# A change to a kernel

A Trainium2 kernel in Tile. Each change is traced through the code before it is run; then its result is given, and at the end why.

## The inputs

From the reference program:

~~~python
D_MODEL = 1024
BATCH = 1
SEQ = 256
DEPTH = 2
N_MIXERS = 2
SB_HEADS = 16
SB_HEAD_DIM = D_MODEL // SB_HEADS
Q_BLOCK = 128
RET_HEADS = 8
RET_QK_DIM = D_MODEL // RET_HEADS
RET_V_DIM = 2 * RET_QK_DIM
RET_CHUNK = 128
ROPE_BASE = 10000.0
N_EXPERTS = 16
N_GROUPS = 4
EXPERTS_PER_GROUP = N_EXPERTS // N_GROUPS
TOP_K = 2
D_EXPERT = D_MODEL // 2
N_SB = (DEPTH + 1) // 2
N_RET = DEPTH // 2
DEEPNORM_ALPHA = (2 * DEPTH) ** 0.25
DEEPNORM_BETA = (8 * DEPTH) ** -0.25
LN_EPS = 1e-5
kernel_name = "hybrid_stickbreak_retention_groupmoe"
_drawn_inputs = setup_inputs
def setup_inputs(seed: int = 0) -> dict:
    key = jax.random.key(seed)
    ks = jax.random.split(key, 20)
    D, F = D_MODEL, D_EXPERT
    nrm = jax.random.normal
    x = nrm(ks[0], (BATCH, SEQ, D), jnp.float32)
    c = nrm(ks[1], (BATCH, D), jnp.float32)
    positions = jnp.broadcast_to(jnp.arange(SEQ, dtype=jnp.int32)[None, :], (BATCH, SEQ))
    ada_w = nrm(ks[2], (DEPTH, 2, D, 3 * D), jnp.float32) * (0.5 * D ** -0.5)
    ada_b = nrm(ks[3], (DEPTH, 2, 3 * D), jnp.float32) * 0.02
    ln_g = 1.0 + 0.02 * nrm(ks[4], (DEPTH, 2, D), jnp.float32)
    ln_b = 0.02 * nrm(ks[5], (DEPTH, 2, D), jnp.float32)
    sb_col = jnp.concatenate([jnp.ones((2 * D,), jnp.float32), jnp.full((D,), DEEPNORM_BETA, jnp.float32)])
    sb_w_in = nrm(ks[6], (N_SB, D, 3 * D), jnp.float32) * (D ** -0.5) * sb_col
    sb_w_out = nrm(ks[7], (N_SB, D, D), jnp.float32) * (D ** -0.5) * DEEPNORM_BETA
    ret_col = jnp.concatenate([jnp.ones((2 * D,), jnp.float32), jnp.full((2 * D,), DEEPNORM_BETA, jnp.float32),
                               jnp.ones((2 * D,), jnp.float32)])
    ret_w_in = nrm(ks[8], (N_RET, D, 6 * D), jnp.float32) * (D ** -0.5) * ret_col
    ret_gn_g = 1.0 + 0.02 * nrm(ks[9], (N_RET, 2 * D), jnp.float32)
    ret_w_out = nrm(ks[10], (N_RET, 2 * D, D), jnp.float32) * ((2 * D) ** -0.5) * DEEPNORM_BETA
    router_w = nrm(ks[11], (D, N_EXPERTS), jnp.float32) * (D ** -0.5)
    router_b = nrm(ks[12], (N_EXPERTS,), jnp.float32) * 0.01
    moe_w_gate = nrm(ks[13], (DEPTH, N_EXPERTS, D, F), jnp.float32) * (D ** -0.5)
    moe_w_up = nrm(ks[14], (DEPTH, N_EXPERTS, D, F), jnp.float32) * (D ** -0.5) * DEEPNORM_BETA
    moe_w_down = nrm(ks[15], (DEPTH, N_EXPERTS, F, D), jnp.float32) * (F ** -0.5) * DEEPNORM_BETA
    return {"x": x, "c": c, "positions": positions, "ada_w": ada_w, "ada_b": ada_b,
            "ln_g": ln_g, "ln_b": ln_b, "sb_w_in": sb_w_in, "sb_w_out": sb_w_out,
            "ret_w_in": ret_w_in, "ret_gn_g": ret_gn_g, "ret_w_out": ret_w_out,
            "router_w": router_w, "router_b": router_b, "moe_w_gate": moe_w_gate,
            "moe_w_up": moe_w_up, "moe_w_down": moe_w_down}
def setup_inputs(seed=0):
    import zlib
    import numpy as np
    out = dict(_drawn_inputs(seed))
    spreads = {}
    factors = {'ret_gn_g': 20.059, 'router_b': 3.995}
    for name, (base, spread) in spreads.items():
        noise = np.random.default_rng([zlib.crc32(name.encode()), seed]).standard_normal(out[name].shape)
        drawn = base * np.exp(spread * noise) if base else spread * noise
        out[name] = __import__('jax').numpy.asarray(drawn.astype(out[name].dtype))
    for name, factor in factors.items():
        out[name] = (out[name] * factor).astype(out[name].dtype)
    return out
~~~

## The kernel

This version passes the check below.

~~~python
import math
from contextlib import ExitStack
import numpy as np
import concourse.bass as bass
import concourse.tile as tile
from concourse import mybir
from concourse._compat import with_exitstack
F32 = mybir.dt.float32
F32R = mybir.dt.float32r
BF16 = mybir.dt.bfloat16
I32 = mybir.dt.int32
AF = mybir.ActivationFunctionType
OP = mybir.AluOpType
AX = mybir.AxisListType
PSUM = bass.MemoryType.PSUM
TCARGS = {"schedule_with_timeline_sim": True}
P = 128
D = 1024
S = 256
NB = S // P
NK = D // P
DEPTH = 2
RH = 8
NE = 16
NG = 4
CAP = 64
ALPHA = (2 * DEPTH) ** 0.25
EPS = 1e-5
RQK = 128
BIG = 1e30
SLOTS = 9
STICK = {"wp": (4, 1024), "opu": (2, 512), "hB": (2, 2048), "E": (2, 512), "aux": (1, 640), "sb": (5, 768),
         "k4": (4, 1024), "qz": (2, 2048), "hA": (2, 2048), "wx": (1, 2048)}
RETEN = {"wp": (4, 1024), "opu": (2, 512), "hA": (2, 2048), "E": (2, 512), "og": (2, 1024), "hB": (2, 2048),
         "sg": (2, 1024), "v": (2, 1024), "rat": (4, 384), "rq": (1, 1024), "rk": (1, 1024), "ro1": (3, 512),
         "ro2": (2, 512)}
SPARSE = {"xn": (2, 1024), "xg": (3, 1024), "t2": (6, 512), "oneh": (2, 256), "pc": (1, 256), "pt": (2, 256),
          "wx": (9, 2048)}
BANKS = {"STICK": {"ps": 3, "po": 1, "pz": 1, "px": 1}, "RETEN": {"ps": 4, "po": 2, "pz": 1}, "SPARSE": {"ps": 8}}
def _const_arrays():
    i = np.arange(P)
    eye = np.eye(P, dtype=np.float32)
    negtri = np.where(i[:, None] >= i[None, :], -1.0, 0.0).astype(np.float32)
    strict = (i[:, None] < i[None, :]).astype(np.float32)
    incl = (i[:, None] <= i[None, :]).astype(np.float32)
    iota = np.broadcast_to(np.arange(1, CAP + 1, dtype=np.float32), (P, CAP))
    w4 = np.broadcast_to(np.arange(NG, 0, -1, dtype=np.float32), (P, NG))
    low = np.broadcast_to((np.arange(4)[None, :] < np.arange(4)[:, None]).astype(np.float32).reshape(1, 16), (P, 16))
    lg = np.log(1.0 - np.exp2(-5.0 - np.arange(RH, dtype=np.float64)))
    gp = np.exp(i[:, None] * lg)
    gm = np.exp(-i[:, None] * lg) * RQK ** -0.5
    gmx = np.exp((P - i[:, None]) * lg) * RQK ** -0.5
    invf = 1.0 / (np.float32(10000.0) ** (np.arange(0, RQK, 2, dtype=np.float32) / np.float32(RQK)))
    invf = np.broadcast_to(invf.astype(np.float32), (P, RQK // 2))
    hide = np.where(strict > 0, 0.0, -BIG).astype(np.float32)
    causal = np.concatenate([hide, np.zeros((P, P), np.float32), hide], 1)
    parts = {"eye": eye, "ones": np.ones((P, P)), "strict": strict, "incl": incl, "iota": iota, "low": low, "w4": w4,
             "gp": gp, "gp2": gp * gp, "gm": gm, "gmx": gmx, "invf": invf,
             "negtri": negtri, "mones": -np.ones((P, P)), "causal": causal}
    off, o = {}, 0
    for n, a in parts.items():
        off[n] = (o, o + a.shape[1])
        o += a.shape[1]
    return np.ascontiguousarray(np.concatenate([np.asarray(a, np.float32) for a in parts.values()], 1)), off
_CONST, _OFF = _const_arrays()
_KEPT = _OFF["negtri"][0]
@with_exitstack
def tile_trunk(ctx, tc, x, c, positions, ada_w, ada_b, ln_g, ln_b, sb_w_in, sb_w_out, ret_w_in, ret_gn_g,
               ret_w_out, router_w, router_b, moe_w_gate, moe_w_up, moe_w_down, const, out, mark=None):
    nc = tc.nc
    V, A, T, G, SY = nc.vector, nc.scalar, nc.tensor, nc.gpsimd, nc.sync
    mark = mark or (lambda s: None)
    cp = ctx.enter_context(tc.tile_pool(name="cp", bufs=1))
    wp = ctx.enter_context(tc.tile_pool(name="wp", bufs=SLOTS))
    mp = ctx.enter_context(tc.tile_pool(name="mp", bufs=2))
    state = {"n": 0}
    def nm(s):
        state["n"] += 1
        return f"{s}{state['n']}"
    def ps(shape=(P, 512), tag="ps"):
        return state["psum"].tile(list(shape), F32, tag=tag, name=nm(tag), bufs=state["banks"][tag])
    TAGS = {"hh": "hA", "hl": "hA", "oh": "hB", "ol": "hB", "wh": "wp", "wl": "wp", "kT": "k4", "v4": "k4",
            "hm": "opu", "rows": "sb", "cpad": "sb", "hT": "xg", "sphT": "xg", "hidT": "t2", "mosg": "t2", "moy": "t2", "moyh": "t2", "moyl": "t2",
            "dy": "t2", "spu": "t2"}
    def phase(name):
        leave()
        state["bufs"], state["banks"], state["name"] = globals()[name], BANKS[name], name
        state["open"] = [tc.tile_pool(name=nm("ph"), bufs=1, reuse_waits="tile"),
                         tc.tile_pool(name=nm("pp"), bufs=1, space=PSUM, reuse_waits="tile")]
        state["cur"], state["psum"] = [p.__enter__() for p in state["open"]]
        state["ring"] = ["w"] * SLOTS + ["wx"] * state["bufs"].get("wx", (0, 0))[0]
        state["at"] = 0
        for tag, (bufs, n) in state["bufs"].items():
            for _ in range(bufs):
                state["cur"].tile([P, n], F32, tag=tag, name=nm("lay"), bufs=bufs)
    def leave():
        for p in reversed(state.get("open", [])):
            p.__exit__(None, None, None)
        state["open"] = []
    def big(shape, name, dt=F32):
        tag = TAGS.get(name, name)
        return state["cur"].tile(list(shape), dt, tag=tag, name=nm(name), bufs=state["bufs"][tag][0])
    def tmp(shape, tag, bufs=2, dt=F32):
        return mp.tile(list(shape), dt, tag=tag, name=nm(tag), bufs=bufs)
    def keep(shape, name, dt=F32):
        return cp.tile(list(shape), dt, tag=name, name=name)
    def load(src):
        tag = state["ring"][state["at"] % len(state["ring"])]
        state["at"] += 1
        if tag == "wx":
            t = big([P, 4, 512], "wx")
        else:
            t = wp.tile([P, 4, 512], F32, tag="w", name=nm("w"))
        SY.dma_start(t, src.rearrange("(k p) f -> p k f", p=P))
        return t
    phase("STICK")
    xrows = x[0].rearrange("(b p) d -> p b d", p=P)
    outrows = out[0].rearrange("(b p) d -> p b d", p=P)
    con = keep([P, _KEPT], "con")
    SY.dma_start(con[:, 0:2 * P], const[:, 0:2 * P])
    C = {n: con[:, a:b] for n, (a, b) in _OFF.items() if b <= _KEPT}
    ident, ones = C["eye"], C["ones"]
    crow = tmp([8, P], "crow", 1)
    SY.dma_start(crow, c[0].rearrange("(k p) -> k p", p=P))
    rows = big([P, 2, P], "rows")
    SY.dma_start(rows[0:96, 0, :], ada_b.rearrange("l s (k p) -> (l s k) p", p=P))
    colp = ps()
    T.transpose(colp[:, 0:8], crow, ident[0:8, 0:8])
    cact = keep([P, NK], "cact")
    A.activation(cact, colp[:, 0:8], AF.Silu)
    cpad = big([P, NK, 32], "cpad")
    G.memset(cpad, 0.0)
    V.tensor_copy(cpad[:, :, 0:1], cact.unsqueeze(2))
    posi = keep([P, NB], "posi", I32)
    wr = keep([P, NK, NE], "wr")
    rb = keep([P, NE], "rb")
    counts = keep([P, 2, P], "counts", BF16)
    col = keep([P, 176], "col")
    def vectors():
        SY.dma_start(rows[0:32, 1, :], ln_g.rearrange("l s (k p) -> (l s k) p", p=P))
        SY.dma_start(rows[32:64, 1, :], ln_b.rearrange("l s (k p) -> (l s k) p", p=P))
        SY.dma_start(rows[64:80, 1, :], ret_gn_g[0].rearrange("(k p) -> k p", p=P))
        cq = ps()
        T.transpose(cq[:, 0:96], rows[0:96, 0, :], ident[0:96, 0:96])
        T.transpose(cq[:, 96:176], rows[0:80, 1, :], ident[0:80, 0:80])
        V.tensor_copy(col, cq[:, 0:176])
        SY.dma_start(con[:, 2 * P:_KEPT], const[:, 2 * P:_KEPT])
        SY.dma_start(posi, positions[0].rearrange("(b p) -> p b", p=P))
        SY.dma_start(wr, router_w.rearrange("(k p) e -> p k e", p=P))
        SY.dma_start(rb, router_b.rearrange("(o e) -> o e", o=1).to_broadcast([P, NE]))
        V.tensor_copy(counts[:, 0, :], C["strict"])
        V.tensor_copy(counts[:, 1, :], ones)
    def gcol(i):
        return col[:, 96 + 8 * i:104 + 8 * i]
    def bcol(i):
        return col[:, 128 + 8 * i:136 + 8 * i]
    def row_ps(cols):
        pt = ps()
        for q in range(4):
            T.matmul(pt[:, q * P:(q + 1) * P], cols[:, q:q + 1].to_broadcast([P, P]), ident,
                     start=(q == 0), stop=(q == 3))
        return pt
    trig = keep([P, 3, NB, 64], "trig")
    def rotary_tables():
        posf = tmp([P, NB], "posf", 1)
        V.tensor_copy(posf, posi)
        ang, nrev, r = [tmp([P, 64], f"ang{q}", 1) for q in range(3)]
        for b in range(NB):
            V.tensor_scalar(ang, C["invf"], posf[:, b:b + 1], None, op0=OP.mult)
            for w, sh in ((0, 0.25), (2, 0.0)):
                V.tensor_scalar(nrev, ang, 1.0 / (2.0 * math.pi), sh, op0=OP.mult, op1=OP.add)
                V.tensor_scalar(nrev, nrev, 12582912.0, None, op0=OP.add)
                V.tensor_scalar(nrev, nrev, -12582912.0, None, op0=OP.add)
                c1, c2 = 6.25, 17.0 / 512.0
                c3 = 2.0 * math.pi - c1 - c2
                V.scalar_tensor_tensor(r, nrev, -c1, ang, op0=OP.mult, op1=OP.add)
                V.scalar_tensor_tensor(r, nrev, -c2, r, op0=OP.mult, op1=OP.add)
                V.scalar_tensor_tensor(r, nrev, -c3, r, op0=OP.mult, op1=OP.add)
                if sh:
                    V.tensor_scalar(r, r, math.pi / 2.0, None, op0=OP.add)
                V.tensor_scalar(r, r, 3.1415925, -3.1415925, op0=OP.min, op1=OP.max)
                A.activation(trig[:, w, b, :], r, AF.Sin)
            V.tensor_scalar(trig[:, 1, b, :], trig[:, 2, b, :], -1.0, None, op0=OP.mult)
    sums = {}
    def ada_part(i, j, on_pe):
        l, s = divmod(i, 2)
        if i not in sums:
            sums[i] = tmp([P, 24], "sums", 3)
        e = big([P, 512], "E")
        o = ps() if on_pe else None
        for kt in range(2):
            wt = load(ada_w[l, s, kt * 512:(kt + 1) * 512, j * 512:(j + 1) * 512])
            for kk in range(4):
                k = 4 * kt + kk
                if on_pe:
                    T.matmul(o[32 * kk:32 * kk + 32, :], cpad[:, k, :], wt[:, kk, :], start=(kt == 0), stop=(kt == 1))
                elif k == 0:
                    V.tensor_scalar(e, wt[:, kk, :], cact[:, 0:1], None, op0=OP.mult)
                else:
                    V.scalar_tensor_tensor(e, wt[:, kk, :], cact[:, k:k + 1], e, op0=OP.mult, op1=OP.add)
        if on_pe:
            A.activation(e, o, AF.Copy)
        def rest():
            tp = ps([P, 4, P], "po" if state["name"] == "RETEN" else "ps")
            for q in range(4):
                T.matmul(tp[:, q, :], e[:, q * P:(q + 1) * P], ones, start=(q == 0), stop=(q == 3))
            V.tensor_tensor(sums[i][:, 4 * j:4 * j + 4], tp[:, :, 0],
                            col[:, 24 * i + 4 * j:24 * i + 4 * j + 4], op=OP.add)
            if j >= 2:
                V.tensor_scalar(sums[i][:, 4 * j:4 * j + 4], sums[i][:, 4 * j:4 * j + 4], 1.0, None, op0=OP.add)
        return rest
    def ada_mod(i):
        m2 = sums[i]
        if i == 0:
            return m2[:, 8:16], m2[:, 0:8]
        mod = tmp([P, 16], "mod", 2)
        V.tensor_tensor(mod[:, 8:16], gcol(i - 1), m2[:, 8:16], op=OP.mult)
        V.tensor_tensor(mod[:, 0:8], bcol(i - 1), m2[:, 8:16], op=OP.mult)
        V.tensor_tensor(mod[:, 0:8], mod[:, 0:8], m2[:, 0:8], op=OP.add)
        return mod[:, 8:16], mod[:, 0:8]
    def gate_row(i):
        gate = tmp([P, D], "gate", 1)
        for j in range(2):
            A.activation(gate[:, j * 512:(j + 1) * 512], row_ps(sums[i][:, 16 + 4 * j:20 + 4 * j]), AF.Copy)
        return gate
    todo, late = [], []
    def plan(i, js, on_pe=False):
        todo.extend((i, j, on_pe) for j in js)
    def fill(n=1):
        for _ in range(n):
            while late:
                late.pop(0)()
            if todo:
                late.append(ada_part(*todo.pop(0)))
    def urgent():
        return tc.high_priority(offset=1500)
    def flush():
        while todo or late:
            fill()
    def split_to(hi, lo, src):
        A.activation(hi, src, AF.Copy)
        return V.tensor_tensor(lo, src, hi, op=OP.subtract).ins
    def pieces(src):
        wt = load(src)
        for h in range(2):
            wh = big([P, 2, 512], "wh", F32R)
            wl = big([P, 2, 512], "wl", F32R)
            split_to(wh, wl, wt[:, 2 * h:2 * h + 2, :])
            for kk in range(2):
                yield 2 * h + kk, wh[:, kk, :], wl[:, kk, :]
    def mm3(dst, lh, ll, rh, rl, start, stop):
        T.matmul(dst, lh, rh, start=start, stop=False)
        T.matmul(dst, lh, rl, start=False, stop=False)
        state["mm"] = T.matmul(dst, ll, rh, start=False, stop=stop).ins
    def dense_tok(hh, hl, w, j, skew=False):
        out_ps = [ps() for _ in range(NB)]
        for kt in range(2):
            work = [(4 * kt + kk, wh, wl, b)
                    for kk, wh, wl in pieces(w[kt * 512:(kt + 1) * 512, j * 512:(j + 1) * 512]) for b in range(NB)]
            if skew and kt == 1:
                work.sort(key=lambda t: (t[3], t[0]))
            for k, wh, wl, b in work:
                mm3(out_ps[b], hh[:, k, b * P:(b + 1) * P], hl[:, k, b * P:(b + 1) * P], wh, wl,
                    k == 0, k == NK - 1)
        return out_ps
    def dense_feat(hh, hl, w, j):
        out_ps = [ps([P, 2, S]) for _ in range(2)]
        for kt in range(2):
            for kk, wh, wl in pieces(w[kt * 512:(kt + 1) * 512, j * 512:(j + 1) * 512]):
                k = 4 * kt + kk
                for m in range(4):
                    mm3(out_ps[m // 2][:, m % 2, :], wh[:, m * P:(m + 1) * P], wl[:, m * P:(m + 1) * P],
                        hh[:, k, :], hl[:, k, :], k == 0 and m % 2 == 0, k == NK - 1 and m % 2 == 1)
        return [out_ps[m // 2][:, m % 2, :] for m in range(4)]
    def transposed(src, k2):
        tp = ps([P, 2, S])
        for q in range(2):
            k = 2 * k2 + q
            for b in range(NB):
                T.transpose(tp[:, q, b * P:(b + 1) * P], src[b][:, k * P:(k + 1) * P], ident)
        return tp
    def shaped(dst, src, sc, sh, k):
        if k % 2:
            V.tensor_scalar(dst, src, sc[:, k:k + 1], sh[:, k:k + 1], op0=OP.mult, op1=OP.add)
        else:
            A.activation(dst, src, AF.Identity, scale=sc[:, k:k + 1], bias=sh[:, k:k + 1])
    def modulated(src, sc, sh):
        hh = big([P, NK, S], "hh", F32R)
        hl = big([P, NK, S], "hl", F32R)
        for k2 in range(NK // 2):
            tp = transposed(src, k2)
            h = big([P, 2, S], "hm")
            for q in range(2):
                shaped(h[:, q, :], tp[:, q, :], sc, sh, 2 * k2 + q)
            last = split_to(hh[:, 2 * k2:2 * k2 + 2, :], hl[:, 2 * k2:2 * k2 + 2, :], h)
        return hh, hl, last
    power = keep([P, 4], "power")
    G.memset(power, -0.5)
    def rstd_of(var, n):
        s = tmp([P, n], f"rs{n}")
        v = tmp([P, n], f"rv{n}")
        V.tensor_scalar(v, var, EPS, None, op0=OP.add)
        G.tensor_tensor(s, v, power[:, 0:n], op=OP.pow)
        u = tmp([P, n], f"ru{n}")
        V.tensor_tensor(u, s, s, op=OP.mult)
        V.tensor_tensor(u, u, v, op=OP.mult)
        V.tensor_scalar(u, u, -0.5, 1.5, op0=OP.mult, op1=OP.add)
        V.tensor_tensor(s, s, u, op=OP.mult)
        return s
    res = keep([P, NB, D], "res")
    def stats_tiles():
        return [tmp([P, 2, 6], f"st{b}", 1) for b in range(NB)]
    def accumulate(b, j, add, st):
        js = slice(j * 512, (j + 1) * 512)
        V.tensor_tensor(res[:, b, js], res[:, b, js], add, op=OP.add)
        if st:
            V.bn_stats(st[b][:, j, :], res[:, b, js])
    def moments(st, b):
        mv = tmp([P, 2], "mv")
        V.bn_aggr(mv, st[b])
        return mv[:, 0:1], rstd_of(mv[:, 1:2], 1)
    def norm(i, kind, st):
        mark(f"ln{i}")
        phase(kind)
        xn = []
        for b in range(NB):
            m, r = moments(st, b)
            t = big([P, D], "xn" if kind == "SPARSE" else "v")
            last = V.tensor_scalar(t, res[:, b, :], m, r, op0=OP.subtract, op1=OP.mult)
            xn.append(t)
        return xn, last.ins
    def affine(i, xn):
        for j in range(2):
            js = slice(j * 512, (j + 1) * 512)
            g, o = row_ps(gcol(i)[:, 4 * j:4 * j + 4]), row_ps(bcol(i)[:, 4 * j:4 * j + 4])
            for b in range(NB):
                V.scalar_tensor_tensor(res[:, b, js], xn[b][:, js], ALPHA, g, op0=OP.mult, op1=OP.mult)
                V.scalar_tensor_tensor(res[:, b, js], o, ALPHA, res[:, b, js], op0=OP.mult, op1=OP.add)
    def out_proj(oh, ol, w, gate, j, st):
        js = slice(j * 512, (j + 1) * 512)
        for b, pt in enumerate(dense_tok(oh, ol, w, j, skew=bool(st) and j == 1)):
            u = big([P, 512], "opu")
            V.tensor_tensor(u, pt, gate[:, js], op=OP.mult)
            accumulate(b, j, u, st)
    def stick_in(hh, hl, half, fill):
        w = sb_w_in[0]
        qz = big([P, 8, S], "qz")
        G.memset(qz, 0.0)
        kT = big([P, 4, S], "kT")
        v = big([P, NB, 512], "v4")
        for m, t in enumerate(dense_feat(hh, hl, w, half)):
            A.activation(qz[0:64, 2 * m, :], t[0:64, :], AF.Copy, scale=0.125)
            A.activation(qz[64:128, 2 * m + 1, :], t[64:128, :], AF.Copy, scale=0.125)
        fill()
        for m, t in enumerate(dense_feat(hh, hl, w, 2 + half)):
            V.tensor_copy(kT[:, m, :], t)
        fill()
        for b, t in enumerate(dense_tok(hh, hl, w, 4 + half)):
            V.tensor_copy(v[:, b, :], t)
        fill()
        return qz, kT, v
    def stick_attn(oh, ol, aux, qz, kT, v, half):
        negtri, mones, causal = aux[:, 0:P], aux[:, P:2 * P], aux[:, 2 * P:5 * P]
        if half == 0:
            tc.keep_in_program_order(A.preload_act_table_set("natural_log_exp_and_others"))
        for m in range(4):
            z = ps([P, 2, 512], "pz")
            for q in range(2):
                T.matmul(z[:, q, 0:256], kT[:, m, 0:P], qz[:, 2 * m + q, :], start=True, stop=False)
                T.matmul(z[:, q, 256:384], kT[:, m, P:S], qz[:, 2 * m + q, P:S], start=False, stop=True)
            a = big([P, 2, 384], "sb")
            V.tensor_tensor(a, z[:, :, 0:384], causal.unsqueeze(1).to_broadcast([P, 2, 384]), op=OP.add)
            e = big([P, 2, 384], "sb")
            A.activation(e, a, AF.Abs)
            A.activation(e, e, AF.Exp, scale=-1.0)
            A.activation(e, e, AF.Ln, bias=1.0)
            V.scalar_tensor_tensor(e, a, 0.0, e, op0=OP.max, op1=OP.add)
            sx = ps([P, 2, 512], "px")
            for q in range(2):
                T.matmul(sx[:, q, 0:384], negtri, e[:, q, :], start=True, stop=False)
                T.matmul(sx[:, q, P:2 * P], mones, e[:, q, 256:384], start=False, stop=True)
            V.tensor_tensor(a, a, sx[:, :, 0:384], op=OP.add)
            A.activation(a, a, AF.Exp)
            o = ps([P, S], "po")
            for q in range(2):
                hc = (2 * m + q) * 64
                T.matmul(o[64 * q:64 * q + 64, :], v[:, 0, hc:hc + 64], a[:, q, 0:256], start=True, stop=False)
                T.matmul(o[64 * q:64 * q + 64, P:S], v[:, 1, hc:hc + 64], a[:, q, 256:384], start=False, stop=True)
            k = 4 * half + m
            split_to(oh[:, k, :], ol[:, k, :], o)
    def rotated(pts):
        ts = []
        for b, pt in enumerate(pts):
            t1 = big([P, 8, 64], "ro1")
            t2 = big([P, 4, 2, 64], "ro2")
            V.tensor_tensor(t1, pt.rearrange("p (h d) -> p h d", d=64),
                            trig[:, 0, b, :].unsqueeze(1).to_broadcast([P, 8, 64]), op=OP.mult)
            p4 = pt.rearrange("p (h u d) -> p h u d", u=2, d=64)
            for u in range(2):
                V.tensor_tensor(t2[:, :, u, :], p4[:, :, 1 - u, :],
                                trig[:, 1 + u, b, :].unsqueeze(1).to_broadcast([P, 4, 64]), op=OP.mult)
            V.tensor_tensor(t1, t1, t2.rearrange("p h u d -> p (h u) d"), op=OP.add)
            ts.append(t1)
        return ts
    def ret_transposes(name, ts):
        dst = big([P, 4, S], name)
        for b, t in enumerate(ts):
            tp = ps([P, 4, P], "po")
            for h in range(4):
                T.transpose(tp[:, h, :], t.rearrange("p (h u) d -> p h (u d)", u=2)[:, h, :], ident)
            A.activation(dst[:, :, b * P:(b + 1) * P], tp, AF.Copy)
        return dst
    def ret_scores(qT, kT, at, half, hp):
        mask = C["incl"].unsqueeze(1).to_broadcast([P, 2, P])
        z2 = ps([P, 2, 512], "pz")
        for u in range(2):
            h = 2 * hp + u
            gh = 4 * half + h
            z = z2[:, u, :]
            T.matmul(z[:, 0:256], kT[:, h, 0:P], qT[:, h, :], start=True, stop=True)
            T.matmul(z[:, 256:384], kT[:, h, P:S], qT[:, h, P:S], start=True, stop=True)
            t = big([P, 384], "rat")
            zd = z.rearrange("p (u n) -> p u n", n=P)[:, 0:3:2, :]
            td = t.rearrange("p (u n) -> p u n", n=P)[:, 0:3:2, :]
            V.scalar_tensor_tensor(td, zd, C["gm"][:, gh:gh + 1], mask, op0=OP.mult, op1=OP.mult)
            A.activation(t[:, P:2 * P], z[:, P:2 * P], AF.Copy, scale=C["gmx"][:, gh:gh + 1])
            at.append(t)
    def ret_values(at, v, half, b):
        o = ps([P, 4, 256], "pz")
        st = tmp([P, 4, 6], "rst")
        mv = tmp([P, 4, 2], "rmv")
        for h in range(4):
            oh = o[:, h, :]
            vh = [v[h // 2][:, mb, (h % 2) * 256:(h % 2) * 256 + 256] for mb in range(NB)]
            if b == 0:
                T.matmul(oh, at[h][:, 0:P], vh[0], start=True, stop=True)
            else:
                T.matmul(oh, at[h][:, P:2 * P], vh[0], start=True, stop=False)
                T.matmul(oh, at[h][:, 2 * P:3 * P], vh[1], start=False, stop=True)
        for h in range(4):
            V.bn_stats(st[:, h, :], o[:, h, :])
        for h in range(4):
            V.bn_aggr(mv[:, h, :], st[:, h, :])
        vv = tmp([P, 4], "rvv")
        V.tensor_tensor(vv, mv[:, :, 1], C["gp2"][:, 4 * half:4 * half + 4], op=OP.mult)
        r = rstd_of(vv, 4)
        V.tensor_tensor(r, r, C["gp"][:, 4 * half:4 * half + 4], op=OP.mult)
        return o, mv, r
    def ret_gated(o, mv, r, sg, b):
        og = big([P, D], "og")
        for h in range(4):
            s = sg[h // 2][:, b, (h % 2) * 256:(h % 2) * 256 + 256]
            A.activation(s, s, AF.Copy, scale=r[:, h:h + 1])
            V.scalar_tensor_tensor(og[:, h * 256:(h + 1) * 256], o[:, h, :], mv[:, h, 0:1], s,
                                   op0=OP.subtract, op1=OP.mult)
        return og
    def ret_joined(og, half):
        oh = big([P, NK, S], "hh" if half else "oh", F32R)
        ol = big([P, NK, S], "hl" if half else "ol", F32R)
        for k2 in range(NK // 2):
            tp = ps([P, 2, S], "po")
            for q in range(2):
                k = 2 * k2 + q
                for b in range(NB):
                    T.transpose(tp[:, q, b * P:(b + 1) * P], og[b][:, k * P:(k + 1) * P], ident)
            for q in range(2):
                k = 2 * k2 + q
                g = col[:, 160 + 8 * half + k:161 + 8 * half + k]
                A.activation(oh[:, k, :], tp[:, q, :], AF.Copy, scale=g)
                V.scalar_tensor_tensor(ol[:, k, :], tp[:, q, :], g, oh[:, k, :], op0=OP.mult, op1=OP.subtract)
        return oh, ol
    def ret_out(oo, half, gate, j, st):
        out_proj(*oo, ret_w_out[0, half * D:(half + 1) * D, :], gate, j, st)
    def retention(xn, hh, hl, st, last, done):
        w = ret_w_in[0]
        oo, held = [], None
        for half in range(2):
            mark(f"ret{half}")
            with tc.issue_after(last):
                qs = rotated(dense_tok(hh, hl, w, half))
                if half == 0:
                    affine(1, xn)
                else:
                    og.append(ret_gated(*ret_values(at, v, 0, 1), sg, 1))
            with tc.issue_after(done):
                fill()
            ks = rotated(dense_tok(hh, hl, w, 2 + half))
            qT = ret_transposes("rq", qs)
            if half == 1:
                oo.append(ret_joined(og, 0))
            fill()
            v, sg, at, og = [], [], [], []
            for u in range(2):
                t = big([P, NB, 512], "v")
                for b, pt in enumerate(dense_tok(hh, hl, w, 4 + 2 * half + u)):
                    A.activation(t[:, b, :], pt, AF.Copy)
                v.append(t)
                if u == 0:
                    kT = ret_transposes("rk", ks)
                else:
                    ret_scores(qT, kT, at, half, 0)
                    ret_scores(qT, kT, at, half, 1)
                fill()
            for u in range(2):
                t = big([P, NB, 512], "sg")
                for b, pt in enumerate(dense_tok(hh, hl, w, 8 + 2 * half + u)):
                    A.activation(t[:, b, :], pt, AF.Silu)
                sg.append(t)
                if u == 0:
                    first = ret_values(at, v, half, 0)
                else:
                    og.append(ret_gated(*first, sg, 0))
                fill()
        mark("rout")
        gate = gate_row(2)
        with tc.issue_after(state["mm"]):
            og.append(ret_gated(*ret_values(at, v, 1, 1), sg, 1))
            ret_out(oo[0], 0, gate, 0, None)
            fill()
            ret_out(oo[0], 0, gate, 1, None)
            oo.append(ret_joined(og, 1))
            flush()
        for j in range(2):
            ret_out(oo[1], 1, gate, j, st)
    def small(shape, tag, dt=F32):
        return state["cur"].tile(list(shape), dt, tag=tag, name=nm(tag), bufs=1)
    def routing(lp):
        BG = NB * NG
        Lb = small([P, NB, NE], "L")
        V.tensor_tensor(Lb, lp[:, :, 0:NE], rb.unsqueeze(1).to_broadcast([P, NB, NE]), op=OP.add)
        L = Lb.rearrange("p b (g f) -> p (b g) f", f=4)
        Le = L.unsqueeze(3).to_broadcast([P, BG, 4, 4])
        Lj = L.unsqueeze(2).to_broadcast([P, BG, 4, 4])
        def flat(a):
            return a.rearrange("p b g -> p (b g)")
        def by4(a):
            return flat(a).unsqueeze(2).to_broadcast([P, BG, 4])
        def bc(a):
            return a.to_broadcast([P, NB, NG])
        gm = small([P, NB, NG], "gm")
        V.tensor_reduce(flat(gm), L, axis=AX.X, op=OP.max)
        ex = small([P, BG, 4], "ex")
        V.tensor_tensor(ex, L, by4(gm), op=OP.subtract)
        A.activation(ex, ex, AF.Exp)
        mx = small([P, NB, 1], "mx")
        V.tensor_reduce(mx, gm, axis=AX.X, op=OP.max)
        gd = small([P, NB, NG], "gd")
        V.tensor_tensor(gd, gm, bc(mx), op=OP.subtract)
        A.activation(gd, gd, AF.Exp)
        gt = small([P, BG, 4, 4], "rgt")
        V.tensor_tensor(gt, Lj, Le, op=OP.is_gt)
        eq = small([P, BG, 4, 4], "req")
        V.tensor_tensor(eq, Lj, Le, op=OP.is_equal)
        eqf = eq.rearrange("p g e j -> p g (e j)")
        V.tensor_tensor(eqf, eqf, C["low"].unsqueeze(1).to_broadcast([P, BG, 16]), op=OP.mult)
        V.tensor_tensor(gt, gt, eq, op=OP.add)
        top2 = small([P, BG, 4], "top2")
        V.tensor_reduce(top2, gt, axis=AX.X, op=OP.add)
        V.tensor_scalar(top2, top2, 2.0, None, op0=OP.is_lt)
        V.tensor_tensor(ex, ex, top2, op=OP.mult)
        sm = small([P, NB, NG], "sm")
        V.tensor_reduce(flat(sm), ex, axis=AX.X, op=OP.add)
        score = small([P, NB, NG], "score")
        V.tensor_tensor(score, gd, sm, op=OP.mult)
        top = small([P, NB, 1], "top")
        V.tensor_reduce(top, score, axis=AX.X, op=OP.max)
        fe = small([P, NB, NG], "fe")
        V.tensor_tensor(fe, score, bc(top), op=OP.is_equal)
        V.tensor_tensor(fe, fe, C["w4"].unsqueeze(1).to_broadcast([P, NB, NG]), op=OP.mult)
        V.tensor_reduce(top, fe, axis=AX.X, op=OP.max)
        selg = small([P, NB, NG], "selg")
        V.tensor_tensor(selg, fe, bc(top), op=OP.is_equal)
        sel = small([P, NB, NE], "sel", BF16)
        V.tensor_tensor(sel.rearrange("p b (g f) -> p (b g) f", f=4), top2, by4(selg), op=OP.mult)
        cnt = ps([P, NB, NE])
        T.matmul(cnt.rearrange("p b e -> p (b e)"), counts[:, 0, :], sel.rearrange("p b e -> p (b e)"),
                 start=True, stop=False)
        T.matmul(cnt[:, 1, :], counts[:, 1, :], sel[:, 0, :], start=False, stop=True)
        pos = small([P, NB, NE], "pos")
        V.scalar_tensor_tensor(pos, cnt, 1.0, sel, op0=OP.add, op1=OP.mult)
        def rest():
            V.reciprocal(sm, sm)
            V.tensor_tensor(ex, ex, by4(sm), op=OP.mult)
            comb = small([P, NB, NE], "comb")
            V.tensor_tensor(comb.rearrange("p b (g f) -> p (b g) f", f=4), ex, by4(selg), op=OP.mult)
            tot = ps([P, NE])
            for b in range(NB):
                T.matmul(tot, counts[:, 1, :], sel[:, b, :], start=(b == 0), stop=(b == NB - 1))
            most = small([P, 1], "most")
            V.tensor_reduce(most, tot, axis=AX.X, op=OP.max)
            flag = small([P, 1], "flag", I32)
            V.tensor_scalar(flag, most, float(CAP), None, op0=OP.is_gt)
            over = small([P, NB, NE], "over")
            V.scalar_tensor_tensor(over, pos, float(CAP), comb, op0=OP.is_gt, op1=OP.mult)
            return comb, over, flag
        return pos, rest
    def spill(l, xn, sc, sh, over, flag, gate):
        fv = nc.values_load(flag[0:1, 0:1], skip_runtime_bounds_check_because="only compared with zero")
        with tc.If(fv > 0):
            for b in range(NB):
                hT = big([P, NK, P], "sphT")
                for k2 in range(NK // 2):
                    tp = ps([P, 2, P])
                    for q in range(2):
                        k = 2 * k2 + q
                        T.transpose(tp[:, q, :], xn[b][:, k * P:(k + 1) * P], ident)
                        shaped(hT[:, k, :], tp[:, q, :], sc, sh, k)
                with tc.For_i(0, NE, 1) as e:
                    def dyn(w, r0, c0):
                        t = big([P, 1, 512], "dy")
                        G.dma_start(t, w[l, bass.ds(e, 1), r0:r0 + P, c0:c0 + 512].rearrange(
                            "e (k p) f -> p (e k) f", p=P))
                        return t
                    def up(w):
                        o = ps()
                        for k in range(NK):
                            t = dyn(w, P * k, 0)
                            T.matmul(o, hT[:, k, :], t[:, 0, :], start=(k == 0), stop=(k == NK - 1))
                        return o
                    pg = up(moe_w_gate)
                    pu = up(moe_w_up)
                    s = big([P, 512], "mosg")
                    A.activation(s, pg, AF.Silu)
                    V.tensor_tensor(s, s, pu, op=OP.mult)
                    tp = ps([P, 4, P])
                    for f in range(4):
                        T.transpose(tp[:, f, :], s[:, f * P:(f + 1) * P], ident)
                    hidT = big([P, 4, P], "hidT")
                    V.tensor_copy(hidT, tp)
                    for j in range(2):
                        po = ps()
                        for f in range(4):
                            t = dyn(moe_w_down, P * f, j * 512)
                            T.matmul(po, hidT[:, f, :], t[:, 0, :], start=(f == 0), stop=(f == 3))
                        u = big([P, 512], "spu")
                        V.scalar_tensor_tensor(u, po, over[:, b, 0:1], gate[:, j * 512:(j + 1) * 512],
                                               op0=OP.mult, op1=OP.mult)
                        accumulate(b, j, u, None)
                    nxt = small([P, NE], "nxt")
                    V.tensor_copy(nxt[:, 0:NE - 1], over[:, b, 1:NE])
                    V.tensor_copy(nxt[:, NE - 1:NE], over[:, b, 0:1])
                    V.tensor_copy(over[:, b, :], nxt)
    def moe(l, i, xn, sc, sh, st, after):
        with urgent():
            hT = [big([P, 4, S], "hT") for _ in range(2)]
            lp = ps([P, NB, P])
            for k2 in range(NK // 2):
                tp = transposed(xn, k2)
                for q in range(2):
                    k = 2 * k2 + q
                    shaped(hT[k // 4][:, k % 4, :], tp[:, q, :], sc, sh, k)
                    for b in range(NB):
                        T.matmul(lp[:, b, :].rearrange("p (r e) -> p r e", e=NE),
                                 hT[k // 4][:, k % 4, b * P:(b + 1) * P],
                                 wr[:, k, :].unsqueeze(1).to_broadcast([P, P // NE, NE]),
                                 start=(k == 0 and b == 0), stop=(k == NK - 1 and b == NB - 1))
            pos, rest = routing(lp)
        def gather(p, between):
            oneh = big([P, NB, 2, CAP], "oneh")
            V.tensor_tensor(oneh, pos[:, :, 2 * p:2 * p + 2].unsqueeze(3).to_broadcast([P, NB, 2, CAP]),
                            C["iota"].unsqueeze(1).unsqueeze(1).to_broadcast([P, NB, 2, CAP]), op=OP.is_equal)
            xg = big([P, NK, P], "xg")
            for kt in range(2):
                gp = ps([P, 4, P])
                for kk in range(4):
                    k = 4 * kt + kk
                    for b in range(NB):
                        T.matmul(gp[:, kk, :], xn[b][:, k * P:(k + 1) * P], oneh[:, b].rearrange("p e s -> p (e s)"),
                                 start=(kk == 0 and b == 0), stop=(kk == 3 and b == NB - 1))
                for kk in range(4):
                    shaped(xg[:, 4 * kt + kk, :], gp[:, kk, :], sc, sh, 4 * kt + kk)
                if kt == 0:
                    between()
            return oneh, xg
        def spread(p, oneh):
            pc = big([P, NB, 2, CAP], "pc")
            V.tensor_tensor(pc, oneh, comb[:, :, 2 * p:2 * p + 2].unsqueeze(3).to_broadcast([P, NB, 2, CAP]),
                            op=OP.mult)
            tpc = ps([P, NB, P])
            for b in range(NB):
                T.transpose(tpc[:, b, :], pc[:, b].rearrange("p e s -> p (e s)"), ident)
            cs = tmp([P, 1], "cs")
            V.tensor_reduce(cs, tpc, axis=AX.XY, op=OP.add)
            pt = big([P, NB, P], "pt", F32R)
            V.tensor_scalar(pt, tpc, 0.0, None, op0=OP.is_gt)
            return pt, cs
        mark(f"m{i}g")
        with urgent():
            nxt = gather(0, lambda: None)
        comb, over, flag = rest()
        held = []
        for p in range(NE // 2):
            mark(f"m{i}p{p}")
            oneh, xg = nxt
            last = p == NE // 2 - 1
            def up(w):
                o = ps()
                for kt in range(2):
                    ts = [load(w[l, 2 * p + u, 512 * kt:512 * kt + 512, :]) for u in range(2)]
                    for kk in range(4):
                        k = 4 * kt + kk
                        for u in range(2):
                            T.matmul(o[64 * u:64 * u + 64, :], xg[:, k, u * CAP:(u + 1) * CAP],
                                     ts[u][:, kk, :], start=(k == 0), stop=(k == NK - 1))
                return o
            pg = up(moe_w_gate)
            while held:
                held.pop(0)()
            sgt = big([P, 512], "mosg")
            A.activation(sgt, pg, AF.Silu)
            if p == 0:
                gate = gate_row(i)
            pu = up(moe_w_up)
            if p == 0:
                affine(i - 1, xn)
            V.tensor_tensor(sgt, sgt, pu, op=OP.mult)
            pt, cs = spread(p, oneh)
            hidT = big([P, 4, P], "hidT")
            def turn():
                tph = ps([P, 4, P])
                for f in range(4):
                    T.transpose(tph[:, f, :], sgt[:, f * P:(f + 1) * P], ident)
                V.tensor_copy(hidT, tph)
            if last:
                turn()
            else:
                nxt = gather(p + 1, turn)
            for j in range(2):
                py = ps()
                ts = [load(moe_w_down[l, 2 * p + u, :, j * 512:(j + 1) * 512]) for u in range(2)]
                for f in range(4):
                    for u in range(2):
                        T.matmul(py[64 * u:64 * u + 64, :], hidT[:, f, u * CAP:(u + 1) * CAP], ts[u][:, f, :],
                                 start=(f == 0), stop=(f == 3))
                y = big([P, 512], "moy")
                V.scalar_tensor_tensor(y, py, cs, gate[:, j * 512:(j + 1) * 512], op0=OP.mult, op1=OP.mult)
                yh = big([P, 512], "moyh", F32R)
                yl = big([P, 512], "moyl", F32R)
                split_to(yh, yl, y)
                def scatter(j=j, yh=yh, yl=yl, pt=pt, s=st if last else None):
                    for b in range(NB):
                        so = ps()
                        T.matmul(so, pt[:, b, :], yh, start=True, stop=False)
                        T.matmul(so, pt[:, b, :], yl, start=False, stop=True)
                        accumulate(b, j, so, s)
                held.append(scatter)
                if j == 1:
                    held.pop(0)()
            if last or p == 1:
                while held:
                    held.pop(0)()
            if p == 1:
                spill(l, xn, sc, sh, over, flag, gate)
            after(p)
    mark("ada0")
    plan(0, range(4), on_pe=True)
    fill()
    vectors()
    fill(2)
    SY.dma_start(res, xrows)
    aux = big([P, 5 * P], "aux")
    fill()
    SY.dma_start(aux, const[:, _KEPT:])
    flush()
    sc, sh = ada_mod(0)
    mark("mod0")
    hh, hl, _ = modulated([res[:, b, :] for b in range(NB)], sc, sh)
    A.activation(res, res, AF.Copy, scale=ALPHA)
    plan(0, range(4, 6))
    plan(1, range(6))
    plan(2, range(4))
    oh = big([P, NK, S], "oh", F32R)
    ol = big([P, NK, S], "ol", F32R)
    for half in range(2):
        mark(f"sin{half}")
        qkv = stick_in(hh, hl, half, fill)
        mark(f"sat{half}")
        stick_attn(oh, ol, aux, *qkv, half)
    mark("sout")
    fill(2)
    gate = gate_row(0)
    st = stats_tiles()
    for j in range(2):
        out_proj(oh, ol, sb_w_out[0], gate, j, st)
        fill()
    flush()
    with urgent():
        xn, last = norm(0, "SPARSE", st)
        sc, sh = ada_mod(1)
    mark("moe1")
    st = stats_tiles()
    moe(0, 1, xn, sc, sh, st, lambda p: rotary_tables() if p == 4 else None)
    with urgent():
        xn, last = norm(1, "RETEN", st)
        sc, sh = ada_mod(2)
        mark("mod2")
        hh, hl, done = modulated(xn, sc, sh)
    plan(2, range(4, 6))
    plan(3, range(6))
    st = stats_tiles()
    retention(xn, hh, hl, st, last, done)
    with urgent():
        xn, last = norm(2, "SPARSE", st)
        sc, sh = ada_mod(3)
    mark("moe3")
    st = stats_tiles()
    moe(1, 3, xn, sc, sh, st, lambda p: None)
    mark("ln3")
    rows_ = []
    for cols in (gcol(3), bcol(3)):
        t = big([P, D], "xn")
        for j in range(2):
            A.activation(t[:, j * 512:(j + 1) * 512], row_ps(cols[:, 4 * j:4 * j + 4]), AF.Copy)
        rows_.append(t)
    for b in range(NB):
        m, r = moments(st, b)
        for j in range(2):
            js = slice(j * 512, (j + 1) * 512)
            y = res[:, b, js]
            V.scalar_tensor_tensor(y, y, m, rows_[0][:, js], op0=OP.subtract, op1=OP.mult)
            V.scalar_tensor_tensor(y, y, r, rows_[1][:, js], op0=OP.mult, op1=OP.add)
            SY.dma_start(outrows[:, b, js], y)
    leave()
_INS = ['x', 'c', 'positions', 'ada_w', 'ada_b', 'ln_g', 'ln_b', 'sb_w_in', 'sb_w_out', 'ret_w_in', 'ret_gn_g',
        'ret_w_out', 'router_w', 'router_b', 'moe_w_gate', 'moe_w_up', 'moe_w_down']
def kernel(**inputs):
    import concourse.bacc as bacc
    from concourse.bass_utils import run_bass_kernel_spmd
    nc = bacc.Bacc("TRN2", target_bir_lowering=False, num_devices=1)
    arrays, args = {}, []
    for name in _INS:
        arrays[f"in_{name}"] = np.ascontiguousarray(inputs[name])
    arrays["in_const"] = _CONST
    for name, a in arrays.items():
        args.append(nc.dram_tensor(name, a.shape, mybir.dt.from_np(a.dtype), kind="ExternalInput").ap())
    o = nc.dram_tensor("out_0_dram", (1, S, D), F32, kind="ExternalOutput").ap()
    with tile.TileContext(nc, **TCARGS) as tc:
        tile_trunk(tc, *args, o)
    r = run_bass_kernel_spmd(nc, [arrays], core_ids=[0])
    return r.results[0]["out_0_dram"]
~~~

## The check

Each version is built for the chip and then run in the instruction-level simulator with its race detector on. The run must end, and the outputs must be finite and agree with the reference within bounds. A version can fail by a data race, a semaphore race, a deadlock, NaN or inf, wrong values, a read of memory that it has not written, or a refusal by the build. The simulator fills memory that was never written with NaN and refuses most reads of bytes that still belong to an earlier tile. Tile gives a tile its slot at its first write; tiles of one tag take their slots in the order in which the code first writes them, while other ready work may be reordered; a deadlock over slots is found when the kernel is built. The race detector takes semaphore waits and drains, with what follows from them, as order. Queue order serves between TensorE's matmuls and transposes, except in the row-tile case below; on another engine it does not order a compute instruction's write after an earlier compute instruction's read, whatever the distance. It also counts as data races, when nothing orders them, two engines on one PSUM bank and 32-partition quadrant, reads included; two matmuls from different row tiles of one tiling mode into one bank and quadrant; and two Pool instructions in which different Q7 cores both read or both write the same 16 partitions, the cores being counted from each operand's start partition. A wait on an engine's compute instruction covers its earlier compute instructions. Most reads of SBUF or PSUM bytes last written under another tensor's name are refused, padding included.

## Change 1, to the kernel above

~~~diff
--- before.py
+++ after.py
@@ -99,6 +99,7 @@
         state["open"] = []
     def big(shape, name, dt=F32):
         tag = TAGS.get(name, name)
+        tag = tag if tag in state["bufs"] else "t2"
         return state["cur"].tile(list(shape), dt, tag=tag, name=nm(name), bufs=state["bufs"][tag][0])
     def tmp(shape, tag, bufs=2, dt=F32):
         return mp.tile(list(shape), dt, tag=tag, name=nm(tag), bufs=bufs)
@@ -201,7 +202,7 @@
         if on_pe:
             A.activation(e, o, AF.Copy)
         def rest():
-            tp = ps([P, 4, P], "po" if state["name"] == "RETEN" else "ps")
+            tp = ps([P, 4, P], "ps" if state["name"] == "SPARSE" else "po")
             for q in range(4):
                 T.matmul(tp[:, q, :], e[:, q * P:(q + 1) * P], ones, start=(q == 0), stop=(q == 3))
             V.tensor_tensor(sums[i][:, 4 * j:4 * j + 4], tp[:, :, 0],
@@ -252,9 +253,9 @@
         T.matmul(dst, lh, rh, start=start, stop=False)
         T.matmul(dst, lh, rl, start=False, stop=False)
         state["mm"] = T.matmul(dst, ll, rh, start=False, stop=stop).ins
-    def dense_tok(hh, hl, w, j, skew=False):
-        out_ps = [ps() for _ in range(NB)]
-        for kt in range(2):
+    def dense_tok(hh, hl, w, j, skew=False, out_ps=None, kts=(0, 1)):
+        out_ps = out_ps or [ps() for _ in range(NB)]
+        for kt in kts:
             work = [(4 * kt + kk, wh, wl, b)
                     for kk, wh, wl in pieces(w[kt * 512:(kt + 1) * 512, j * 512:(j + 1) * 512]) for b in range(NB)]
             if skew and kt == 1:
@@ -263,9 +264,9 @@
                 mm3(out_ps[b], hh[:, k, b * P:(b + 1) * P], hl[:, k, b * P:(b + 1) * P], wh, wl,
                     k == 0, k == NK - 1)
         return out_ps
-    def dense_feat(hh, hl, w, j):
-        out_ps = [ps([P, 2, S]) for _ in range(2)]
-        for kt in range(2):
+    def dense_feat(hh, hl, w, j, out_ps=None, kts=(0, 1)):
+        out_ps = out_ps or [ps([P, 2, S]) for _ in range(2)]
+        for kt in kts:
             for kk, wh, wl in pieces(w[kt * 512:(kt + 1) * 512, j * 512:(j + 1) * 512]):
                 k = 4 * kt + kk
                 for m in range(4):
@@ -284,10 +285,9 @@
             V.tensor_scalar(dst, src, sc[:, k:k + 1], sh[:, k:k + 1], op0=OP.mult, op1=OP.add)
         else:
             A.activation(dst, src, AF.Identity, scale=sc[:, k:k + 1], bias=sh[:, k:k + 1])
-    def modulated(src, sc, sh):
-        hh = big([P, NK, S], "hh", F32R)
-        hl = big([P, NK, S], "hl", F32R)
-        for k2 in range(NK // 2):
+    def modulated(src, sc, sh, into=None, k2s=range(NK // 2)):
+        hh, hl = into or [big([P, NK, S], n, F32R) for n in ("hh", "hl")]
+        for k2 in k2s:
             tp = transposed(src, k2)
             h = big([P, 2, S], "hm")
             for q in range(2):
@@ -342,20 +342,22 @@
             u = big([P, 512], "opu")
             V.tensor_tensor(u, pt, gate[:, js], op=OP.mult)
             accumulate(b, j, u, st)
-    def stick_in(hh, hl, half, fill):
+    def stick_in(hh, hl, half, fill, begun=None):
         w = sb_w_in[0]
+        kts = (1,) if begun else (0, 1)
+        pq, pk, pv = begun or (None, None, None)
         qz = big([P, 8, S], "qz")
         G.memset(qz, 0.0)
         kT = big([P, 4, S], "kT")
         v = big([P, NB, 512], "v4")
-        for m, t in enumerate(dense_feat(hh, hl, w, half)):
+        for m, t in enumerate(dense_feat(hh, hl, w, half, pq, kts)):
             A.activation(qz[0:64, 2 * m, :], t[0:64, :], AF.Copy, scale=0.125)
             A.activation(qz[64:128, 2 * m + 1, :], t[64:128, :], AF.Copy, scale=0.125)
         fill()
-        for m, t in enumerate(dense_feat(hh, hl, w, 2 + half)):
+        for m, t in enumerate(dense_feat(hh, hl, w, 2 + half, pk, kts)):
             V.tensor_copy(kT[:, m, :], t)
         fill()
-        for b, t in enumerate(dense_tok(hh, hl, w, 4 + half)):
+        for b, t in enumerate(dense_tok(hh, hl, w, 4 + half, False, pv, kts)):
             V.tensor_copy(v[:, b, :], t)
         fill()
         return qz, kT, v
@@ -753,43 +755,58 @@
                 spill(l, xn, sc, sh, over, flag, gate)
             after(p)
     mark("ada0")
-    plan(0, range(4), on_pe=True)
-    fill()
+    ready = [ada_part(0, j, True) for j in (0, 2)]
+    SY.dma_start(res[:, :, 0:512], xrows[:, :, 0:512])
     vectors()
-    fill(2)
-    SY.dma_start(res, xrows)
-    aux = big([P, 5 * P], "aux")
-    fill()
-    SY.dma_start(aux, const[:, _KEPT:])
-    flush()
+    for f in ready:
+        f()
     sc, sh = ada_mod(0)
     mark("mod0")
-    hh, hl, _ = modulated([res[:, b, :] for b in range(NB)], sc, sh)
+    rx = [res[:, b, :] for b in range(NB)]
+    hh, hl, _ = modulated(rx, sc, sh, k2s=(0, 1))
+    pq = [ps([P, 2, S]) for _ in range(2)]
+    pk = ps([P, 2, 2, S], "pz")
+    pv = ps([P, 2, 512], "px")
+    begun = (pq, [pk[:, u] for u in range(2)], [pv[:, u] for u in range(2)])
+    dense_feat(hh, hl, sb_w_in[0], 0, begun[0], (0,))
+    dense_feat(hh, hl, sb_w_in[0], 2, begun[1], (0,))
+    dense_tok(hh, hl, sb_w_in[0], 4, False, begun[2], (0,))
+    ready = [ada_part(0, j, True) for j in (1, 3)]
+    SY.dma_start(res[:, :, 512:D], xrows[:, :, 512:D])
+    aux = big([P, 5 * P], "aux")
+    SY.dma_start(aux, const[:, _KEPT:])
+    for f in ready:
+        f()
+    with urgent():
+        modulated(rx, sc, sh, (hh, hl), (2, 3))
     A.activation(res, res, AF.Copy, scale=ALPHA)
     plan(0, range(4, 6))
     plan(1, range(6))
-    plan(2, range(4))
     oh = big([P, NK, S], "oh", F32R)
     ol = big([P, NK, S], "ol", F32R)
     for half in range(2):
         mark(f"sin{half}")
-        qkv = stick_in(hh, hl, half, fill)
+        qkv = stick_in(hh, hl, half, fill, None if half else begun)
         mark(f"sat{half}")
         stick_attn(oh, ol, aux, *qkv, half)
     mark("sout")
-    fill(2)
+    flush()
     gate = gate_row(0)
     st = stats_tiles()
     for j in range(2):
         out_proj(oh, ol, sb_w_out[0], gate, j, st)
-        fill()
-    flush()
     with urgent():
         xn, last = norm(0, "SPARSE", st)
         sc, sh = ada_mod(1)
     mark("moe1")
     st = stats_tiles()
-    moe(0, 1, xn, sc, sh, st, lambda p: rotary_tables() if p == 4 else None)
+    plan(2, range(4))
+    def between(p):
+        if p == 6:
+            rotary_tables()
+        elif p < 6:
+            fill()
+    moe(0, 1, xn, sc, sh, st, between)
     with urgent():
         xn, last = norm(1, "RETEN", st)
         sc, sh = ada_mod(2)
~~~

### Trace

1. Hunks in order.
- `big`: an unknown tag becomes "t2"; reaches `E` in SPARSE.
- `rest`: bank tag is now "po" outside SPARSE, so STICK changes from "ps".
- `dense_tok`, `dense_feat`: caller-supplied accumulators and a subset of `kts`.
- `modulated`: `into` and `k2s`.
- `stick_in`: `begun`, finishing with kt=1.
- Prologue: ada parts 0 and 2, half of `res`, kt=0 of three projections, parts 1 and 3, the other half.
- Plan for block 2, parts 0..3, moves from STICK into the first `moe`; `rotary_tables` moves to p==6; `flush()` moves before `gate_row(0)`.

2. Are the modulation columns written before use? Part j writes `sums[0][:, 4j:4j+4]`. Parts 0 and 2 give columns 0:4 and 8:12. `ada_mod(0)` returns `m2[:, 8:16], m2[:, 0:8]`, and `k2s=(0, 1)` uses k=0..3, so exactly those columns. k=4..7 needs 4:8 and 12:16, from parts 1 and 3, whose `f()` calls precede `modulated(rx, sc, sh, (hh, hl), (2, 3))`. The `j >= 2` increment of one stays inside `rest`. Bias comes from `col`, written in `vectors()` before either `rest` runs.

3. Is `res` loaded where it is read? k2=0,1 transposes columns 0..511, loaded by the first DMA. k2=2,3 reads 512..1023, loaded by the second. The ALPHA scaling follows all transposes in the code, and Tile tracks that write after read. `aux` is still filled before `stick_attn`. Closed.

4. Do the early accumulators have correct shape and banks? `pk` is [P,2,2,256], 1024 fp32 = 4 KiB, two banks; `pk[:, u]` is [P,2,256], one bank. `pv[:, u]` is [P,512], one bank. STICK has ps 3, po 1, pz two banks and px two banks: eight, unchanged. Arguments align: `dense_tok(..., 4, False, begun[2], (0,))` fills skew, out_ps, kts. Weight columns 0, 2, 4 are the ones used by half 0.

5. Do the split accumulation groups survive? In `dense_feat`, start is `k == 0 and m % 2 == 0`. For a bank at k=0: m=0 clears the bits over the bank and overwrites; m=1 finds clear bits and overwrites. k=1..3 add. In `stick_in` kts=(1,), k=4..7 have start False and add; the stop is at k=7, m odd. The Trainium skill's PSUM page says a `first_mm` clears only its own bank and quadrants, and no other tile takes these banks meanwhile. For `pv`, k=0 starts each bank separately. The sum is over all eight k.

6. Can the open `pq` tiles starve "ps"? Order: colp, o(0), o(2), cq, tp, tp, pq0, pq1, o(1), o(3), tp, tp. With pq0 and pq1 held there is one spare slot. o(1) is released after `A.activation(e, o, AF.Copy)`; its `rest` uses "po", not "ps". Then o(3) takes it, then tp for k2=2, released by `shaped`, then k2=3. A strict rotation would hand o(3) the slot of pq0, which cannot be released before k=4..7 exist; but Tile allocates from a pool of free slots, so the spare is reused. Not a cycle. During `stick_in` half 0, each `fill()` uses only "po", so it asks for no "ps".

7. "pz", "px" and "po": `pk` is last read by the copies to kT, before the first `z`. `pv` is last read by the copies to v, before `sx`. "po" holds `rest` tiles and attention `o`, one at a time; each is consumed right after its matmuls. All operands of `rest` have K=128, so no different row tiles meet. Closed.

8. E in the prologue: two buffers. Parts 0 and 2 occupy both, and both are read by their `rest` before parts 1 and 3 write theirs. Those two fit again. `cpad` stays live until parts 1 and 3, one of five "sb" slots.

9. Loads: parts 0,2 use ring positions 0..3, the three kt=0 pieces 4..6, parts 1,3 use 7..10, position 9 being "wx". Each load's consumers follow in code without needing a later load. "wp" has four half-size pieces, two per step, released by matmuls into open banks. No cycle.

10. Does STICK finish its plan? Parts 4,5 of block 0 and six of block 1 make eight; six `fill` calls run and `flush()` drains the rest before `gate_row(0)` reads columns 16:24. No E tile crosses the phase change.

11. SPARSE: `E` is absent from its table, so it maps to "t2", 512 floats, six slots, and [P,512] fits. Is six enough? At p=0 no E is live. At p=1..4 one E is held from `after(p-1)` until the next `fill`. Count for p=2: at the start E, yh1, yl1 from before; the held scatter frees two. mosg: 2. hidT: 3; mosg is freed by `turn`. y0, yh0, yl0: 5 with E and hidT. y0 is freed by the subtract. y1: 5. yh1: 6. yl1 needs one more: hidT's last reader is the j=1 down matmul, which precedes y1, so hidT is free and the set is E, yh0, yl0, y1, yh1, yl1 = 6. It fits exactly. Then `held.pop(0)()` frees yh0, yl0, and `fill` runs the old `rest` before taking a new E.

12. The spill at p=1 has E live from p=0, leaving five slots. `held` is emptied first. Inside the loop at most mosg or hidT, spu and dy tiles are live; dy tiles are released by their matmuls. E is written before the If and read after it, as `xn` is. It closes on those counts.

13. Are block 2's parts finished? p0 part 0; p1 rest 0, part 1; p2 part 2; p3 part 3; p4 rest 3; p5 nothing. `ada_mod(2)` after `norm(1, ...)` reads columns 0:16, all written. "late" is empty before RETEN. `rest` in SPARSE uses "ps" with eight banks. `sums` has three buffers: blocks 0,1,2, and block 3 takes block 0's after `gate_row(0)`.

14. `trig` is written at p==6 and first read outside `rotary_tables` by `rotated` in RETEN. The added Vector work there uses its own `tmp` tags. No new memory growth arises: the slot tables are unchanged.

15. Weighing: every moved read has its writer ahead of it, and groups split across kt keep one start. The riskiest new access is `E` in the full "t2" tag, closed by hidT's last matmul before y1; next is o(3) beside open `pq`, closed by free-slot allocation and `A.activation(e, o, AF.Copy)`. The forecast is a pass, with the remaining doubt on a slot deadlock.

Verdict before the run: it passes the check (chance of passing: 82 in 100).

### Result

The version deadlocked.

~~~text
DeadlockException: Deadlock detected!
Tile wx531_2468 (needed by I-2469, InstDMACopy from kernel.py::115) is waiting for a slot of tag 'wx' of pool 'ph249' (bufs=9); all of that tag's slots are held by wx487_2284, wx489_2291, wx490_2293, wx491_2303, wx492_2305, wx495_2318, wx496_2320, wx497_2330, wx498_2332.
Tile pc540_2514 (needed by I-2515, InstTensorTensor from kernel.py::679) is waiting for a slot of tag 'pc' of pool 'ph249' (bufs=1); all of that tag's slots are held by pc499_2343.
Tile oneh586_2696 (needed by I-2697, InstTensorTensor from kernel.py::662) is waiting for a slot of tag 'oneh' of pool 'ph249' (bufs=2); all of that tag's slots are held by oneh504_2353, oneh545_2524.
Tile w530_2466 (needed by I-2467, InstDMACopy from kernel.py::115) is waiting for a slot of tag 'w' of pool 'wp' (bufs=9); all of that tag's slots are held by w486_2278, w510_2389, w511_2391, w516_2408, w517_2410, w525_2441, w526_2447, w528_2454, w529_2456.
Tile dy412_2047 (needed by I-2012, BassTileConditionalBlock from kernel.py::601) is waiting for a slot of tag 't2' of pool 'ph249' (bufs=6); only 1 of that tag's slots is held (by E364_1832), but this control-flow block can't start until as many are free as its body uses.
If the tiles on a line above must be live at the same time, raise bufs= for their tag or give some of them another tag.
  line 854, in kernel: with tile.TileContext(nc, **TCARGS) as tc:
~~~

## Trying a fix

The deciding line is the last: `dy412_2047`, wanted by the conditional block from line 601, finds only `E364_1832` holding tag 't2', but the block starts only when as many of the six slots are free as its body uses. The change maps `E` to "t2" in SPARSE, and `between(0)` calls `fill()`, which writes block 2's part 0. Its last reader is `rest`, run by the next `fill()` in `after(1)`, after `spill` in `if p == 1`. That `rest` first writes a "ps" tile, a tag that the body uses too, so by the order of first writes it stays behind the block: the tile waits on work behind the block, and the block waits on the tile. The 'w', 'wx', 'pc' and 'oneh' lines are later work stuck behind it. Step 12 counted live tiles instead of the block's reservation. One repair is to leave no `E` open across `spill`; starting the fills in `after(1)`, already behind it, needs no extra slot.

~~~diff
--- before.py
+++ after.py
@@ -805,5 +805,5 @@
         if p == 6:
             rotary_tables()
-        elif p < 6:
+        elif 0 < p < 6:
             fill()
     moe(0, 1, xn, sc, sh, st, between)
~~~

With held scatters drained and no `E` open, all six "t2" slots come free before the block. Parts 0 to 3 now start in `after(1)` to `after(4)`, and `after(5)` runs the last `rest`, so columns 0:16 are complete before `ada_mod(2)` and `late` is empty. From p=2 to p=5 the peak stays six, with `hidT` released before `yl1`. The remaining risk is that exact fit, or a race or value fault in the rearranged prologue, which the build failure hid. Chance of passing: 86 in 100.

The patched version passed the check.

The run confirms the cure: with no `E` held when `spill` starts, the version builds and passes, prologue included, though the patched version was not run on a chip. It adds no order beyond what is needed. The cure gives up only the fill in `after(0)`: parts 0 to 3 each start one step later, and every moved part stays moved. Emptying `late` just before `spill` is another place to mend, which no run tested.

## Why change 1 failed

The rule is the one the message states, here for tag 't2': this conditional block can't start until as many of that tag's slots are free as its body uses. Before the change, `E` had no tag in SPARSE and no fill ran there. The "t2" tiles of straight-line code, `moyh` and `moyl` included, had their last uses ahead of the block, because `if last or p == 1:` empties `held` just before `spill`.

On a chip. The build stops while the instructions are being ordered, so no program exists and nothing reaches a chip.

The trace in hindsight. Step 12 went wrong. It wrote that E leaves "five slots" and that "at most mosg or hidT, spu and dy tiles are live", assuming the block draws slots one by one as ordinary code does. Its comparison "as `xn` is" holds for the order of the accesses but gives no safety: `xn` crosses the block in its own tag, which the body never takes, while E shares "t2" with `dy`, `mosg`, `hidT` and `spu`.

The printed code showed the clue: `held` is drained ahead of `spill`, but `late` has no such drain, since `spill` precedes `after(p)`.

Step 11's peak of six for straight-line code recounts correctly, but it does not cover the block. Its starting set for p=2 is false: `if last or p == 1:` has already emptied `held`, so yh1 and yl1 are not carried into p=2, as they are into p=3. The peak does not depend on them, and the patched version passes with it. Step 15 repeated the miss by ranking hidT's release as the risk.

To carry over. When a change keeps a tile alive across a Tile conditional block, check whether its tag is one the body also uses, and whether its last reader comes after the block. At the block's start, count the free slots of a tag that the body takes, such as "t2" here, against the whole body's use and not against the tiles live at once inside it; here, where the body uses more than six "t2" tiles, that means all six slots.
